# A change to a kernel

A Trainium2 kernel in Tile for eight cores. Each change is traced through the code before it is run; then its result is given, and at the end why.

## The inputs

From the reference program:

~~~python
D_MODEL = 1024
BATCH = 1
SEQ = 512
DEPTH = 1
ATT_HEADS = 8
ATT_HEAD_DIM = 64
ATT_WIDTH = ATT_HEADS * ATT_HEAD_DIM
ROPE_FRACTION_DIV = 4
ATT_ROPE_DIM = ATT_HEAD_DIM // ROPE_FRACTION_DIV
ROPE_THETA = 500000.0
IDX_HEADS = 4
IDX_DIM = 64
IDX_ROPE_DIM = IDX_DIM // ROPE_FRACTION_DIV
TOPK_MAX = 256
Q_BLOCK = 128
RET_HEADS = 4
RET_QK_DIM = 64
RET_V_DIM = 128
RET_QK_WIDTH = RET_HEADS * RET_QK_DIM
RET_V_WIDTH = RET_HEADS * RET_V_DIM
RET_CHUNK = 128
RET_THETA = 10000.0
MIX_WIDTH = ATT_WIDTH + RET_V_WIDTH
SPLITS = (ATT_WIDTH, ATT_WIDTH, ATT_WIDTH, ATT_WIDTH,
          IDX_HEADS * IDX_DIM, IDX_DIM, IDX_HEADS,
          RET_QK_WIDTH, RET_QK_WIDTH, RET_V_WIDTH, RET_V_WIDTH)
IN_WIDTH = 4 * ATT_WIDTH + IDX_HEADS * IDX_DIM + IDX_DIM + IDX_HEADS + 2 * RET_QK_WIDTH + 2 * RET_V_WIDTH
EPS = 1e-6
kernel_name = "hymba_dsa_retention_gated_layer"
_drawn_inputs = setup_float32
def setup_float32(seed: int = 0) -> dict:
    key = jax.random.key(0)
    kx, kg, kin, kout, kf = jax.random.split(key, 5)
    x = jax.random.normal(kx, (BATCH, SEQ, D_MODEL), jnp.float32)
    norm_gain = 1.0 + 0.02 * jax.random.normal(kg, (DEPTH, D_MODEL), jnp.float32)
    w_in = jax.random.normal(kin, (DEPTH, D_MODEL, IN_WIDTH), jnp.float32) * (D_MODEL ** -0.5)
    w_out = jax.random.normal(kout, (DEPTH, MIX_WIDTH, D_MODEL), jnp.float32) * (MIX_WIDTH ** -0.5)
    final_gain = 1.0 + 0.02 * jax.random.normal(kf, (D_MODEL,), jnp.float32)
    return {"x": x, "norm_gain": norm_gain, "w_in": w_in, "w_out": w_out, "final_gain": final_gain}
def setup_float32(seed=0):
    import zlib
    import numpy as np
    out = dict(_drawn_inputs(seed))
    spreads = {}
    factors = {'norm_gain': 2.987, 'final_gain': 2.874}
    for name, (base, spread) in spreads.items():
        noise = np.random.default_rng([zlib.crc32(name.encode()), seed]).standard_normal(out[name].shape)
        drawn = base * np.exp(spread * noise) if base else spread * noise
        out[name] = __import__('jax').numpy.asarray(drawn.astype(out[name].dtype))
    for name, factor in factors.items():
        out[name] = (out[name] * factor).astype(out[name].dtype)
    return out
def setup_inputs():
    return {k: jnp.asarray(v).astype(jnp.bfloat16) for k, v in setup_float32(0).items()}
~~~

## The kernel

This version passes the check below.

~~~python
import numpy as np
import ml_dtypes
import concourse.bass as bass
import concourse.tile as tile
from concourse import mybir
from concourse.libnrt import PhysicalAddress, get_dma_mask_from_physical, logical_to_physical_core_id
BF = mybir.dt.bfloat16
F32 = mybir.dt.float32
ALU = mybir.AluOpType
ACTF = mybir.ActivationFunctionType
AX = mybir.AxisListType
GROUPS = [list(range(8))]
PE, DVE, ACT = mybir.EngineType.PE, mybir.EngineType.DVE, mybir.EngineType.Activation
EPS = 1e-6
NEG = -1.0e36
def input_shard_spec():
    return {"x": (None, ("core_a", "core_b"), None)}
def _route(arm, rank):
    me = arm.logical % 8
    phys = logical_to_physical_core_id(arm.logical - me + rank, arm.node_id_4)
    pa = PhysicalAddress.from_phys(phys, node_id=arm.node_id_4)
    return me, pa, get_dma_mask_from_physical(arm.pa.phys, phys)
def _engines_from(arm, rank):
    phys = logical_to_physical_core_id(arm.logical - arm.logical % 8 + rank, arm.node_id_4)
    return bin(get_dma_mask_from_physical(phys, arm.pa.phys)).count("1")
def _tables():
    def ang(pos, half, theta):
        inv = 1.0 / (theta ** (np.arange(half, dtype=np.float64) / half))
        return pos[None, :].astype(np.float64) * inv[:, None]
    gam = 1.0 - 2.0 ** (-5.0 - np.arange(4, dtype=np.float64))
    per = np.zeros((8, 128, 1536), np.float32)
    pf = np.zeros((8, 128, 34), np.float32)
    for c in range(8):
        s = c % 2
        own = np.arange(64 * c, 64 * c + 64)
        sib = np.arange(64 * (c ^ 1), 64 * (c ^ 1) + 64)
        tok = np.concatenate([own, sib])
        a = ang(tok, 8, 500000.0)
        cosA = np.ones((128, 128)); sinA = np.zeros((128, 128))
        for h in range(2):
            cosA[h * 64:h * 64 + 8] = np.cos(a); cosA[h * 64 + 8:h * 64 + 16] = np.cos(a)
            sinA[h * 64:h * 64 + 8] = -np.sin(a); sinA[h * 64 + 8:h * 64 + 16] = np.sin(a)
        b = ang(tok, 32, 10000.0)
        c64 = np.concatenate([np.cos(b), np.cos(b)], 0)
        s64 = np.concatenate([-np.sin(b), np.sin(b)], 0)
        per[c, :, 0:128] = cosA
        ao = a[:, :64].T
        for hl in range(2):
            q = slice(hl * 64, hl * 64 + 64)
            pf[c, q, 0:8] = np.cos(ao); pf[c, q, 8:16] = np.cos(ao)
            pf[c, q, 16:24] = -np.sin(ao); pf[c, q, 24:32] = np.sin(ao)
        pf[c, :, 32] = np.tile(np.where(own + 1 < 128, 2.0 * (own + 1) - 512, -257.0), 2)
        per[c, :, 128:256] = sinA
        for hh in range(2):
            dec = (gam[2 * s + hh] ** (256.0 - tok)) * 0.125
            per[c, hh * 64:hh * 64 + 64, 256:384] = c64 * dec
            per[c, hh * 64:hh * 64 + 64, 384:512] = s64 * dec
            for blk in range(2):
                dq = gam[2 * blk + hh] ** (own - 256.0)
                per[c, hh * 64:hh * 64 + 64, 512 + blk * 64:576 + blk * 64] = c64[:, :64] * dq
                per[c, hh * 64:hh * 64 + 64, 640 + blk * 64:704 + blk * 64] = s64[:, :64] * dq
        for u in range(2):
            key = (16 * np.arange(2)[:, None, None] + 64 * np.arange(8)[None, :, None] + 32 * u
                   + np.arange(16)[None, None, :]).reshape(-1)
            tiny = ((0x0D80 - key).astype(np.uint16)).view(ml_dtypes.bfloat16).astype(np.float32)
            per[c, u * 64:u * 64 + 64, 768:1024] = np.where(key[None, :] <= own[:, None], tiny[None, :], NEG)
        for ss in range(2):
            for p in range(4):
                R = 2 * p + ss
                key = np.concatenate([64 * R + np.arange(64), 64 * (R ^ 1) + np.arange(64)])
                per[c, :, 1024 + ss * 256 + p * 64:1024 + ss * 256 + p * 64 + 64] = key[:, None] <= own[None, :]
    st = np.zeros((128, 512), np.float32)
    for h in range(2):
        for d in range(16):
            st[h * 64 + (d + 8) % 16, h * 64 + d] = 1.0
        for d in range(64):
            st[h * 64 + (d + 32) % 64, 128 + h * 64 + d] = 1.0
    st[:, 256:384] = np.eye(128)
    for r in range(128):
        st[r, 384 + r % 64] = 1.0
        st[r, 448 + r % 64] = 1.0
    return per.astype(ml_dtypes.bfloat16), st.astype(ml_dtypes.bfloat16), pf
def kernel(tc, ins, outs):
    nc = tc.nc
    x = ins["x"][0]
    w_in = ins["w_in"][0]
    w_out = ins["w_out"][0]
    gain = ins["norm_gain"]
    fgain = ins["final_gain"]
    out = outs[0][0]
    per_np, st_np, pf_np = _tables()
    per_d = nc.inline_tensor(per_np, name="per_core")
    st_d = nc.inline_tensor(st_np, name="stat_bf")
    pf_d = nc.inline_tensor(pf_np, name="per_core_f")
    pid = nc.sync.partition_id()
    s = pid % 2
    with tc.sbuf_pool(name="sb", bufs=1) as sb, tc.psum_pool(name="ps", bufs=1) as pp, \
            tc.sbuf_pool(name="wk", bufs=4) as wk, tc.manual_schedule():
        def T(shape, dt, name, pool=None, **kw):
            return (pool or sb).tile(shape, dt, name=name, **kw)
        def bank(name, tag, dt=F32, cols=512, parts=128):
            return pp.tile([parts, cols], dt, name=name, tag=tag, bufs=(3 if tag == "W" else 1))
        nc.scalar.preload_act_table(ACTF.Exp)
        x_sb = T([128, 1024], BF, "x_sb")
        nc.sync.dma_start(out=x_sb[0:64, :], in_=x[bass.ds(s * 64, 64), :])
        stat = T([128, 512], BF, "stat")
        nc.scalar.dma_start(out=stat[:], in_=st_d[:, :])
        g8 = T([8, 128], BF, "g8")
        nc.scalar.dma_start(out=g8[:], in_=gain.rearrange("o (a p) -> (o a) p", p=128))
        def wview(lo, n):
            return w_in[:, bass.ds(lo, n)].rearrange("(a p) c -> p a c", p=128)
        widx = T([128, 8, 324], BF, "widx")
        for g in range(2):
            nc.sync.dma_start(out=widx[:, g * 4:g * 4 + 4, :], in_=wview(2048, 324)[:, g * 4:g * 4 + 4, :])
        pf = T([128, 34], F32, "pf")
        nc.sync.dma_start(out=pf[:], in_=pf_d[bass.ds(pid, 1), :, :].rearrange("o p f -> (o p) f"))
        nc.sync.dma_start(out=x_sb[64:128, :], in_=x[bass.ds(64 - s * 64, 64), :])
        wk_a = T([128, 8, 256], BF, "wk_a")
        nc.sync.dma_start(out=wk_a[:], in_=wview(s * 256 + 512, 256))
        wv_a = T([128, 8, 256], BF, "wv_a")
        nc.sync.dma_start(out=wv_a[:], in_=wview(s * 256 + 1024, 256))
        per = T([128, 1536], BF, "per")
        nc.sync.dma_start(out=per[:], in_=per_d[bass.ds(pid, 1), :, :].rearrange("o p f -> (o p) f"))
        wk_r = T([128, 8, 128], BF, "wk_r")
        nc.sync.dma_start(out=wk_r[:], in_=wview(s * 128 + 2628, 128))
        wv_r = T([128, 8, 256], BF, "wv_r")
        wq_a = T([128, 8, 512], BF, "wq_a")
        wq_r = T([128, 8, 256], BF, "wq_r")
        wg = T([128, 2, 8, 256], BF, "wg")
        wo = T([128, 8, 1024], BF, "wo")
        fg = T([128, 512], BF, "fg")
        wov = w_out.rearrange("(a p) c -> p a c", p=128)
        def loads_after_ki(after):
            nc.gpsimd.tensor_copy(wv_r[0:1, 0, 0:1], after)
            nc.sync.dma_start(out=wv_r[:], in_=wview(s * 256 + 2884, 256))
            nc.sync.dma_start(out=wq_a[:], in_=wview(0, 512))
            nc.sync.dma_start(out=wq_r[:], in_=wview(2372, 256))
        def loads_after_kv(after):
            nc.gpsimd.tensor_copy(wg[0:1, 0, 0, 0:1], after)
            nc.sync.dma_start(out=wg[:, 0, :, :], in_=wview(s * 256 + 1536, 256))
            nc.sync.dma_start(out=wg[:, 1, :, :], in_=wview(s * 256 + 3396, 256))
            for hf in range(2):
                nc.sync.dma_start(out=fg[hf * 64:hf * 64 + 64, :],
                                  in_=fgain[hf * 512:hf * 512 + 512].unsqueeze(0).broadcast_to([64, 512]))
            nc.sync.dma_start(out=wo[:, 0:4, :], in_=wov[:, 0:4, :])
        def loads_after_gates(after):
            nc.gpsimd.tensor_copy(wo[0:1, 4, 0:1], after)
            nc.sync.dma_start(out=wo[:, 4:8, :], in_=wov[:, 4:8, :])
        pA, pR = stat[:, 0:128], stat[:, 128:256]
        ident = stat[:, 256:384]
        LL = stat[:, 384:512]
        IIb = stat[:, 384:448]
        cosA, sinA = per[:, 0:128], per[:, 128:256]
        cosKR, sinKR = per[:, 256:384], per[:, 384:512]
        cosQR, sinQR = per[:, 512:640], per[:, 640:768]
        ibias = per[:, 768:1024]
        maskT = per[:, 1024:1536].rearrange("q (s p r) -> q s p r", s=2, p=4)
        ki_all = T([128, 8, 2, 64], BF, "ki_all")
        kv_all = T([128, 8, 516], BF, "kv_all")
        kr_all = T([128, 8, 384], BF, "kr_all")
        fin_all = T([128, 8, 512], BF, "fin_all")
        sg = T([128, 8, 64], BF, "sg")
        warm = T([128, 512], BF, "warm")
        nc.vector.memset(warm[:], 0.0)
        nc.vector.memset(fin_all[:], 0.0)
        nc.vector.memset(sg[:], 0.0)
        mhalf = T([128, 4], F32, "mhalf")
        nc.gpsimd.memset(mhalf[:], -0.5)
        eps_c = T([128, 1], F32, "eps_c")
        nc.gpsimd.memset(eps_c[:], EPS)
        ones = T([128, 128], BF, "ones")
        nc.gpsimd.memset(ones[:], 1.0)
        qabd = T([128, 4, 128], BF, "qabd")
        nc.gpsimd.memset(qabd[:], 0.0)
        qrbd = T([128, 2, 128], BF, "qrbd")
        nc.gpsimd.memset(qrbd[:], 0.0)
        Bf = T([128, 8, 64], BF, "Bf")
        nc.gpsimd.memset(Bf[:], 0.0)
        top = T([128, 2, 64], F32, "top")
        nc.gpsimd.memset(top[:], -3.0e38)
        IIIIt = T([128, 128], F32, "IIII")
        nc.gpsimd.tensor_copy(IIIIt[:], LL)
        II, IIII = IIIIt[:, 0:64], IIIIt[:]
        swt = T([128, 128], F32, "swapf")
        for o in range(2):
            nc.gpsimd.tensor_copy(swt[:, o * 64:o * 64 + 64], ident[:, 64 - o * 64:128 - o * 64])
        swapf = swt[:]
        coll = tc.collective(replica_groups=GROUPS, shared_outs=[ki_all[:], kr_all[:], kv_all[:], sg[:], fin_all[:]], sems=6)
        cc = coll.__enter__()
        sem_ki, sem_kr, sem_kv, sem_g, *sem_f = cc.sems
        pwarm = bank("pwarm", "O")
        def keep_warm(n):
            for i in range(n):
                nc.tensor.matmul(pwarm[:], lhsT=warm[:, 0:128], rhs=warm[:], start=True, stop=True)
        keep_warm(8)
        pgt = bank("pgt", "S3", BF, 512)
        nc.tensor.transpose(pgt[:, 0:8], g8[:], ident[0:8, 0:8])
        gT = T([128, 8], F32, "gT")
        nc.vector.tensor_copy(gT[:], pgt[:, 0:8])
        xrt = [bank(f"xrt{g}", f"S{g}", BF, 512) for g in range(2)]
        for j in range(8):
            nc.tensor.transpose(xrt[j // 4][:, j % 4 * 64:j % 4 * 64 + 64], x_sb[0:64, j * 128:j * 128 + 128], ident[0:64, 0:64])
        keep_warm(3)
        junk = T([128, 1024], BF, "junk")
        ss = T([128, 1], F32, "ss")
        ms = T([128, 1], F32, "ms")
        rstd = T([128, 1], F32, "rstd")
        own, sib = slice(0, 64), slice(64, 128)
        nc.scalar.activation(junk[own, :], x_sb[own, :], ACTF.Square, accum_out=ss[own, :])
        xg = T([128, 8, 64], F32, "xg")
        uhl = T([128, 8, 2, 64], BF, "uhl")
        for g in range(2):
            q = slice(g * 4, g * 4 + 4)
            nc.vector.tensor_tensor(xg[:, q, :], xrt[g][:, 0:256].rearrange("p (a t) -> p a t", a=4),
                                    gT[:, q].unsqueeze(2).broadcast_to([128, 4, 64]), ALU.mult)
            nc.scalar.copy(uhl[:, q, 0, :], xg[:, q, :])
        nc.vector.tensor_scalar(ms[own, :], ss[own, :], 1.0 / 1024, EPS, ALU.mult, ALU.add)
        nc.gpsimd.tensor_tensor(rstd[own, :], ms[own, :], mhalf[own, 0:1], ALU.pow)
        for g in range(2):
            q = slice(g * 4, g * 4 + 4)
            nc.vector.tensor_tensor(uhl[:, q, 1, :], xg[:, q, :], uhl[:, q, 0, :], ALU.subtract)
        nc.scalar.activation(junk[sib, :], x_sb[sib, :], ACTF.Square, accum_out=ss[sib, :])
        pzk = bank("pzk", "S2")
        pzq = bank("pzq", "W")
        for a in range(8):
            w = uhl[:, a, :, :].rearrange("p h t -> p (h t)")
            nc.tensor.matmul(pzk[:, 0:68], lhsT=w, rhs=widx[:, a, 256:324], start=(a == 0), stop=(a == 7))
        for a in range(8):
            w = uhl[:, a, :, :].rearrange("p h t -> p (h t)")
            nc.tensor.matmul(pzq[:, 0:256], lhsT=w, rhs=widx[:, a, 0:256], start=(a == 0), stop=(a == 7))
        pdd = bank("pdd", "S3")
        nc.tensor.matmul(pdd[:, 0:1], lhsT=IIII[0:64, :], rhs=rstd[own, :], start=True, stop=True)
        rdd = T([128, 1], F32, "rdd")
        nc.vector.tensor_copy(rdd[:], pdd[:, 0:1])
        DII = T([128, 64], F32, "DII")
        nc.vector.tensor_scalar(DII[:], II, rdd[:], None, ALU.mult)
        def irope(z, n, nm):
            zr = T([128, n, 2, 64], F32, "zr" + nm)
            t1 = T([128, n, 16], F32, "t1" + nm)
            t2 = T([128, n, 16], F32, "t2" + nm)
            nc.vector.tensor_tensor(t1[:], z[:, :, 0:16], pf[:, 0:16].unsqueeze(1).broadcast_to([128, n, 16]), ALU.mult)
            for j in range(2):
                nc.vector.tensor_tensor(t2[:, :, j * 8:j * 8 + 8], z[:, :, 8 - j * 8:16 - j * 8],
                                        pf[:, 16 + j * 8:24 + j * 8].unsqueeze(1).broadcast_to([128, n, 8]), ALU.mult)
            for u in range(2):
                nc.scalar.copy(zr[:, :, u, 16:64], z[:, :, 16:64])
                nc.vector.tensor_tensor(zr[:, :, u, 0:16], t1[:], t2[:], ALU.add)
            return zr
        nc.vector.tensor_scalar(ms[sib, :], ss[sib, :], 1.0 / 1024, EPS, ALU.mult, ALU.add)
        nc.gpsimd.tensor_tensor(rstd[sib, :], ms[sib, :], mhalf[sib, 0:1], ALU.pow)
        keep_warm(3)
        zk_i = irope(pzk[:, 0:64].rearrange("p (h d) -> p h d", h=1), 1, "k")
        pki = bank("pki", "S0")
        nc.tensor.matmul(pki[:, 0:64], lhsT=zk_i[:, 0, :, :].rearrange("p u d -> p (u d)"), rhs=DII[:], start=True, stop=True)
        xs = T([128, 1024], BF, "xs")
        nc.vector.tensor_scalar(xs[:], x_sb[:], rstd[:], None, ALU.mult)
        zw = T([128, 4], F32, "zw")
        nc.scalar.copy(zw[:], pzk[:, 64:68])
        ki_s = T([128, 2, 64], BF, "ki_s")
        nc.scalar.copy(ki_s[:, 0, :], pki[:, 0:64])
        nc.vector.tensor_tensor(ki_s[:, 1, :], pki[:, 0:64], ki_s[:, 0, :], ALU.subtract)
        cc.remote_dma_broadcast_einops(ki_all[:], ki_s[:], remote_sem=sem_ki, repeat="R p h f -> S p R h f")
        loads_after_ki(ki_s[0:1, 1, 0:1])
        zq_i = irope(pzq[:, 0:256].rearrange("p (h d) -> p h d", h=4), 4, "q")
        uT = T([128, 8, 128], BF, "uT")
        for g in range(2):
            pt = bank(f"xt{g}", "W", BF, 512)
            for j in range(4):
                nc.tensor.transpose(pt[:, j * 128:(j + 1) * 128], xs[:, (g * 4 + j) * 128:(g * 4 + j + 1) * 128], ident)
            nc.vector.tensor_tensor(uT[:, g * 4:g * 4 + 4, :], pt[:].rearrange("p (a t) -> p a t", a=4),
                                    gT[:, g * 4:g * 4 + 4].unsqueeze(2).broadcast_to([128, 4, 128]), ALU.mult)
        keep_warm(2)
        qs = T([128, 4, 64], BF, "qs")
        for g in range(2):
            pqi = bank(f"pqi{g}", f"S{1 + 2 * g}")
            for h in range(2):
                nc.tensor.matmul(pqi[:, h * 64:h * 64 + 64], lhsT=zq_i[:, 2 * g + h, :, :].rearrange("p u d -> p (u d)"),
                                 rhs=II, start=True, stop=True)
            qf = qs[:, 2 * g:2 * g + 2, :].rearrange("p h t -> p (h t)")
            nc.scalar.copy(qf, pqi[:, 0:128])
            nc.vector.tensor_tensor(qf[64:128, :], pqi[64:128, 0:128], qf[64:128, :], ALU.subtract)
        pwi = bank("pwi", "S2")
        nc.tensor.matmul(pwi[:, 0:4], lhsT=IIII, rhs=zw[:], start=True, stop=True)
        wi = T([128, 4], F32, "wi")
        nc.vector.tensor_copy(wi[:], pwi[:, 0:4])
        cc.wait_inc(sem_ki, 16, acquire=[ki_all[:]])
        rl = T([128, 4, 256], F32, "rl")
        sc = T([128, 256], F32, "sc")
        for g in range(2):
            pss = bank(f"pss{g}", f"S{2 * g}")
            for j in range(2):
                for u in range(2):
                    for hl in range(2):
                        nc.tensor.matmul(pss[u * 64:u * 64 + 64, j * 256:j * 256 + 256], lhsT=qs[:, 2 * g + j, :],
                                         rhs=ki_all[:, :, hl, u * 32:u * 32 + 32].rearrange("q R (v i) -> q v R i", v=2), start=(hl == 0), stop=(hl == 1))
            for j in range(2):
                h = 2 * g + j
                nc.scalar.activation(rl[:, h, :], pss[:, j * 256:j * 256 + 256], ACTF.Relu)
                nc.vector.scalar_tensor_tensor(sc[:], rl[:, h, :], wi[:, h:h + 1], ibias if h == 0 else sc[:], ALU.mult, ALU.add)
        ROUNDS = 7
        scv = sc[:].rearrange("q (v k) -> q v k", v=2)
        sw = T([128, 2, 128], F32, "sw")
        for k in range(ROUNDS):
            src = scv if k == 0 else sw[:]
            for v in range(2):
                nc.vector.max(top[:, v, k * 8:k * 8 + 8], src[:, v, :])
            if k < ROUNDS - 1:
                for v in range(2):
                    nc.vector.match_replace(sw[:, v, :], top[:, v, k * 8:k * 8 + 8], src[:, v, :], -3.0e38)
        m1 = T([128, 2, 2, 32], F32, "m1")
        for j, op in enumerate((ALU.max, ALU.min)):
            nc.vector.tensor_tensor(m1[:, j, :, :].rearrange("q a b -> q (a b)"), top[:, 0, :], top[:, 1, ::-1], op)
        m2 = [T([128, 64], F32, f"m2{i}") for i in range(2)]
        for j, op in enumerate((ALU.min, ALU.max)):
            nc.vector.tensor_tensor(m2[0][:, j * 32:j * 32 + 32], m1[:, j, 0, :], m1[:, j, 1, :], op)
        cur = 0
        for st in (16, 8, 4, 2, 1):
            a = m2[cur][:].rearrange("q (n t s) -> q n t s", t=2, s=st)
            o = m2[1 - cur][:].rearrange("q (n t s) -> q n t s", t=2, s=st)
            for j, op in enumerate((ALU.max, ALU.min)):
                nc.vector.tensor_tensor(o[:, :, j, :], a[:, :, 0, :], a[:, :, 1, :], op)
            cur = 1 - cur
        mid = m2[cur]
        def b4(ap, n, w):
            return ap.unsqueeze(1).broadcast_to([128, n, w])
        full = slice(0, 128)
        halves = [slice(0, 64), slice(64, 128)]
        v3 = lambda ap, n: ap.rearrange("p (h t) -> p h t", h=n)
        def rope(eng, o_list, z, zr, cos, sin, n, w, nm):
            a1 = T([128, n, w], F32, nm + "a")
            a2 = T([128, n, w], F32, nm + "b")
            c = b4(cos, n, w) if n > 1 and len(cos.shape) == 2 else cos
            sn = b4(sin, n, w) if n > 1 and len(sin.shape) == 2 else sin
            eng.tensor_tensor(a1[:], z, c, ALU.mult)
            eng.tensor_tensor(a2[:], zr, sn, ALU.mult)
            for o, q in o_list:
                eng.tensor_tensor(o, a1[q], a2[q], ALU.add)
        def project(ps, o, w, n, rhs):
            for blk in range(n):
                for a in range(8):
                    nc.tensor.matmul(ps[:, o + blk * rhs:o + blk * rhs + rhs], lhsT=w[:, a, blk * 128:blk * 128 + 128],
                                     rhs=uT[:, a, 0:rhs], start=(a == 0), stop=(a == 7))
        def take(ps, n, scale, nm):
            z = T([128, n], BF, "z" + nm)
            nc.scalar.mul(z[:], ps, scale) if scale != 1.0 else nc.scalar.copy(z[:], ps)
            return z
        def rotate(z, n, perm, nm):
            pz = bank("pz" + nm, "W")
            nc.tensor.matmul(pz[:, 0:n], lhsT=perm, rhs=z[:], start=True, stop=True)
            zr = T([128, n], BF, "zr" + nm)
            nc.scalar.copy(zr[:], pz[:, 0:n])
            return zr
        def project_rows(ps, w):
            for a in range(8):
                nc.tensor.matmul(ps, lhsT=uT[:, a, :], rhs=w[:, a, :], start=(a == 0), stop=(a == 7))
        pay = T([128, 516], BF, "pay")
        payv = pay[:, 256:516].rearrange("p (h d) -> p h d", h=4)
        nc.gpsimd.memset(payv[:, :, 64:65], 2.0)
        pay_r = T([128, 384], BF, "pay_r")
        psk = bank("psk", "W")
        project(psk, 0, wk_a, 2, 128)
        zk = take(psk[:, 0:256], 256, 1.0, "k")
        psv = bank("psv", "W")
        project_rows(psv[:, 0:256], wv_a)
        nc.scalar.copy(payv[:, :, 0:64], psv[:, 0:256].rearrange("p (h d) -> p h d", h=4))
        zkro = rotate(zk, 256, pA, "k")
        rope(nc.gpsimd, [(v3(pay[:, 0:256], 2), full)], v3(zk[:], 2), v3(zkro[:], 2), cosA, sinA, 2, 128, "rk")
        cc.remote_dma_broadcast_einops(kv_all[:], pay[:], remote_sem=sem_kv, repeat="R p f -> S p R f")
        pskr = bank("pskr", "W")
        project(pskr, 0, wk_r, 1, 128)
        zkr = take(pskr[:, 0:128], 128, 1.0, "kr")
        psvr = bank("psvr", "W")
        project_rows(psvr[:, 0:256], wv_r)
        nc.scalar.copy(pay_r[:, 128:384], psvr[:, 0:256])
        zkrr = rotate(zkr, 128, pR, "kr")
        rope(nc.gpsimd, [(v3(pay_r[:, 0:128], 1), full)], v3(zkr[:], 1), v3(zkrr[:], 1), v3(cosKR, 1), v3(sinKR, 1), 1, 128, "rkr")
        cc.remote_dma_broadcast_einops(kr_all[:], pay_r[:], remote_sem=sem_kr, repeat="R p f -> S p R f")
        loads_after_kv(pay_r[0:1, 0:1])
        psq = bank("psq", "W")
        project(psq, 0, wq_a, 4, 64)
        zq = take(psq[:, 0:256], 256, 0.125, "q")
        psqr = bank("psqr", "W")
        project(psqr, 0, wq_r, 2, 64)
        zqr = take(psqr[:, 0:128], 128, 1.0, "qr")
        keep_warm(2)
        zqro = rotate(zq, 256, pA, "q")
        rope(nc.gpsimd, [(qabd[q, :, i * 64:i * 64 + 64], q) for i, q in enumerate(halves)], v3(zq[:], 4),
             v3(zqro[:], 4), cosA[:, 0:64], sinA[:, 0:64], 4, 64, "rq")
        zqrr = rotate(zqr, 128, pR, "qr")
        rope(nc.gpsimd, [(qrbd[q, :, i * 64:i * 64 + 64], q) for i, q in enumerate(halves)], v3(zqr[:], 2),
             v3(zqrr[:], 2), v3(cosQR, 2), v3(sinQR, 2), 2, 64, "rqr")
        gA = T([128, 2, 4, 64], BF, "gA")
        def gates(half):
            psg = bank(f"psg{half}", "W")
            project(psg, 0, wg[:, half, :, :], 2, 128)
            th = T([128, 256], F32, f"th{half}")
            nc.scalar.activation(th[:], psg[:, 0:256], ACTF.Tanh, scale=0.5)
            return psg, th
        def gate_mul(half, psg, th):
            for o in (1, 0):
                v = lambda ap: ap.rearrange("p (b o t) -> p b o t", b=2, o=2)[:, :, o, :]
                nc.vector.scalar_tensor_tensor(gA[:, o, 2 * half:2 * half + 2, :], v(th[:]), 1.0, v(psg[:, 0:256]), ALU.add, ALU.mult)
        def share_gates():
            sgv = sg[:].rearrange("p (h x b) t -> p x h b t", h=2, x=2)
            for arm in tc.SwitchCoreId([mybir.EngineType.Pool], n=128):
                me, pa, mask = _route(arm, arm.logical % 8 ^ 1)
                assert _engines_from(arm, me ^ 1) == 16
                for h in range(2):
                    cc.remote_dma(sgv[:, me % 2, h, :, :], gA[:, 1, 2 * h:2 * h + 2, :], remote_sem=sem_g, pid=pa.pnc,
                                  routing_id=pa.rid, dma_engine_mask=mask)
                nc.gpsimd.tensor_copy(sgv[:, me % 2, :, :, :], gA[:, 0, :, :].rearrange("p (h b) t -> p h b t", h=2))
            loads_after_gates(gA[0:1, 0, 0, 0:1])
            cc.wait_inc(sem_g, 32, acquire=[sg[:]])
        mixT = T([128, 8, 64], BF, "mixT")
        ST = []
        def ret_scores(sh):
            if True:
                pr = bank(f"pr{sh}", f"S{sh}")
                for p in range(4):
                    nc.tensor.matmul(pr[:, p * 128:p * 128 + 128], lhsT=kr_all[:, 2 * p + sh, 0:128], rhs=qrbd[:, sh, :],
                                     start=True, stop=True)
                st_ = T([128, 4, 2, 64], BF, f"st{sh}")
                nc.vector.tensor_tensor(st_[:], pr[:].rearrange("q (p h r) -> q p h r", p=4, h=2),
                                        maskT[:, sh, :, :].unsqueeze(2).broadcast_to([128, 4, 2, 64]), ALU.mult)
                ST.append(st_)
        def ret_values():
            pyr = bank("pyr", "W")
            for h in range(4):
                for p in range(4):
                    nc.tensor.matmul(pyr[h // 2 * 64:h // 2 * 64 + 64, h % 2 * 128:h % 2 * 128 + 128], lhsT=ST[h // 2][:, p, h % 2, :],
                                     rhs=kr_all[:, 2 * p + h // 2, 128 + (h % 2) * 128:256 + (h % 2) * 128],
                                     start=(p == 0), stop=(p == 3))
            return pyr
        def ret_norm(pyr):
            ssr = T([128, 2], F32, "ssr")
            for h in range(2):
                nc.scalar.activation(junk[:, 0:128], pyr[:, h * 128:h * 128 + 128], ACTF.Square, accum_out=ssr[:, h:h + 1])
            rr = T([128, 2], F32, "rr")
            nc.gpsimd.tensor_scalar(ssr[:], ssr[:], 4.0 / 128, 4.0 * EPS, ALU.mult, ALU.add)
            nc.gpsimd.tensor_tensor(rr[:], ssr[:], mhalf[:, 0:2], ALU.pow)
            return rr
        def ret_scale(pyr, rr):
            yr = T([128, 2, 128], BF, "yr")
            for h in range(2):
                nc.scalar.activation(yr[:, h, :], pyr[:, h * 128:h * 128 + 128], ACTF.Copy, scale=rr[:, h:h + 1])
            return yr
        def ret_mix(yr):
            pyt = bank("pyt", "W", BF, 256)
            for h in range(2):
                nc.tensor.transpose(pyt[:, h * 128:h * 128 + 128], yr[:, h, :], ident)
            nc.vector.tensor_tensor(mixT[:, 4:8, :].rearrange("p (b a) t -> p a b t", a=2),
                                    pyt[:].rearrange("p (a b t) -> p a b t", a=2, b=2), sg[:, 4:8, :].rearrange("p (b a) t -> p a b t", a=2), ALU.mult)
        kvs = kv_all[:].rearrange("q (p s) f -> q s p f", s=2)
        Bs = T([128, 8, 64], BF, "Bs")
        def start_scores(b):
            t = bank(f"S{b}", f"S{b}")
            nc.tensor.matmul(t[:], lhsT=qabd[:, b, :], rhs=kvs[:, b // 2, :, (b % 2) * 128:(b % 2) * 128 + 128],
                             start=True, stop=False)
            return t
        def start_keys(b, tag="W"):
            st = bank(f"st{b}", tag)
            for p in range(4):
                nc.tensor.matmul(st[:, p * 128:p * 128 + 128], lhsT=kvs[:, b // 2, p, (b % 2) * 128:(b % 2) * 128 + 128],
                                 rhs=qabd[:, b, :], start=(p == 0), stop=False)
            return st
        def mask(thr):
            for u in range(2):
                q = slice(u * 64, u * 64 + 64)
                nc.vector.tensor_scalar(Bf[q, :, u * 32:u * 32 + 32].rearrange("q R (v i) -> q R v i", v=2),
                                        sc[q, :].rearrange("q (v R i) -> q R v i", v=2, i=16), thr[q, :], -1.0e30,
                                        ALU.is_lt, ALU.mult)
            for o in range(2):
                nc.scalar.copy(Bs[:].rearrange("q (p o) j -> q p o j", o=2)[:, :, o, :],
                               Bf[:].rearrange("q (p o) j -> q p o j", o=2)[:, :, 1 - o, :])
        po = []
        def residual():
            po[:] = [bank("po", "O") if not po else po[0]]
            for hf in range(2):
                nc.tensor.matmul(po[0][hf * 64:hf * 64 + 64, :], lhsT=ident[:, 0:64], rhs=x_sb[:, hf * 512:hf * 512 + 512],
                                 start=True, stop=False)
        def oproj(a, stop=False):
            for hf in range(2):
                nc.tensor.matmul(po[0][hf * 64:hf * 64 + 64, :], lhsT=mixT[:, a, :], rhs=wo[:, a, hf * 512:hf * 512 + 512],
                                 start=False, stop=stop)
        bad_i = T([1, 1], mybir.dt.int32, "bad_i")
        nthr = T([128, 1], F32, "nthr")
        cs = T([128, 1], F32, "cs")
        ce = T([128, 1], F32, "ce")
        def count_signs():
            nc.scalar.mul(nthr[:], thr[:], -1.0)
            nc.scalar.activation(junk[:, 0:256], sc[:], ACTF.Sign, bias=nthr[:], accum_out=cs[:])
        def count_rows():
            pc = bank("pc", "S0")
            nc.tensor.matmul(pc[:, 0:1], lhsT=IIII, rhs=cs[:], start=True, stop=True)
            nc.vector.tensor_tensor(ce[:], pc[:, 0:1], pf[:, 32:33], ALU.subtract)
        def count_all():
            pe2 = bank("pe2", "S0")
            nc.tensor.matmul(pe2[0:1, 0:1], lhsT=ce[:], rhs=ce[:], start=True, stop=True)
            nc.vector.tensor_copy(bad_i[:], pe2[0:1, 0:1])
        def attention(S, SK, first):
            dg, PT, PY, yn = [], [], [], []
            def masked(b):
                B = (Bs if b // 2 else Bf)[:].rearrange("q R j -> q (R j)")
                nc.tensor.matmul(S[b][:], lhsT=LL, rhs=B, start=False, stop=True)
                nm = T([128, 1], F32, "nm", wk)
                nc.vector.tensor_reduce(nm[:], S[b][:], AX.X, ALU.max, negate=True)
                d = T([128, 128], BF, "dg", wk)
                (nc.gpsimd if first else nc.vector).tensor_scalar(d[:], ident, nm[:], None, ALU.mult)
                dg.append(d)
            def by_keys(b):
                B = (Bs if b // 2 else Bf)[:].rearrange("q (p o) j -> q p (o j)", o=2)
                for p in range(4):
                    nc.tensor.matmul(SK[b][:, p * 128:p * 128 + 128], lhsT=B[:, p, :], rhs=LL, start=False, stop=False)
            def expo(b):
                st = SK[b]
                for p in range(4):
                    nc.tensor.matmul(st[:, p * 128:p * 128 + 128], lhsT=ones[:], rhs=dg[b][:], start=False, stop=(p == 3))
                t = T([128, 4, 2, 64], BF, "PT", wk)
                nc.scalar.activation(t[:].rearrange("q p h r -> q (p h r)"), st[:], ACTF.Exp)
                PT.append(t)
            def values(b):
                py = bank(f"py{b}", f"S{b}")
                PY.append(py)
                for hh in range(2):
                    q = slice(hh * 64, hh * 64 + 64)
                    for p in range(4):
                        v = 256 + ((b % 2) * 2 + hh) * 65
                        nc.tensor.matmul(py[q, 0:65], lhsT=PT[b][:, p, hh, :], rhs=kvs[:, b // 2, p, v:v + 65],
                                         start=(p == 0), stop=(p == 3))
                ri = T([128, 1], F32, "ri", wk)
                nc.vector.reciprocal(ri[:], py[:, 64:65])
                t = T([128, 64], BF, "yn", wk)
                nc.vector.tensor_scalar(t[:], py[:, 0:64], ri[:], None, ALU.mult)
                yn.append(t)
                return b
            def mix(b):
                pm = PY[b][:, 128:192]
                for hh in range(2):
                    q = slice(hh * 64, hh * 64 + 64)
                    nc.tensor.matmul(pm[q, :], lhsT=yn[b][q, :], rhs=IIb[q, :], start=True, stop=True)
                nc.vector.tensor_tensor(mixT[:, b, :], pm, sg[:, b, :], ALU.mult)
            masked(0)
            masked(1)
            by_keys(0)
            masked(2)
            masked(3)
            if first:
                g0 = gates(0)
            expo(0)
            if first:
                g1 = gates(1)
                gate_mul(0, *g0)
                gate_mul(1, *g1)
                share_gates()
            SK.append(start_keys(1))
            by_keys(1)
            expo(1)
            if first:
                cc.wait_inc(sem_kr, 16, acquire=[kr_all[:]])
                ret_scores(0)
                ret_scores(1)
            SK.append(start_keys(2))
            by_keys(2)
            expo(2)
            SK.append(start_keys(3))
            by_keys(3)
            expo(3)
            values(0)
            values(1)
            if first:
                pyr = ret_values()
                rr = ret_norm(pyr)
            values(2)
            values(3)
            if first:
                yr = ret_scale(pyr, rr)
            for b in range(4):
                mix(b)
            residual()
            for a in range(3):
                oproj(a)
            if first:
                ret_mix(yr)
                count_rows()
                count_all()
            for a in range(3, 8):
                oproj(a, a == 7)
        keep_warm(9)
        psw = bank("psw", "W")
        nc.tensor.matmul(psw[:, 0:64], lhsT=swapf, rhs=mid[:], start=True, stop=True)
        cc.wait_inc(sem_kv, 16, acquire=[kv_all[:]])
        S = [start_scores(b) for b in range(4)]
        SK = [start_keys(0)]
        M = T([128, 64], F32, "M")
        nc.vector.tensor_tensor(M[:], mid[:], psw[:, 0:64][:, ::-1], ALU.max)
        thr = T([128, 1], F32, "thr")
        nc.vector.tensor_reduce(thr[:], M[:], AX.X, ALU.min)
        nc.vector.tensor_scalar(thr[:], thr[:], -1.0e35, None, ALU.max)
        mask(thr)
        count_signs()
        attention(S, SK, True)
        nc.scalar.preload_act_table(ACTF.Sqrt)
        bad = nc.values_load(bad_i[:], engines=[PE, DVE, ACT], min_val=0, max_val=1 << 30)
        with tc.If(bad > 0):
            A = T([128, 128], F32, "A")
            sa = T([128, 256], F32, "sa")
            for k in range(16):
                src = sc if k == 0 else sa
                nc.vector.max(A[:, k * 8:k * 8 + 8], src[:])
                if k < 15:
                    nc.vector.match_replace(sa[:], A[:, k * 8:k * 8 + 8], src[:], -3.0e38)
            psw2 = bank("psw2", "W")
            nc.tensor.matmul(psw2[:, 0:128], lhsT=swapf, rhs=A[:], start=True, stop=True)
            M2 = T([128, 128], F32, "M2")
            nc.vector.tensor_tensor(M2[:], A[:], psw2[:, 0:128][:, ::-1], ALU.max)
            thr2 = T([128, 1], F32, "thr2")
            nc.vector.tensor_reduce(thr2[:], M2[:], AX.X, ALU.min)
            nc.vector.tensor_scalar(thr2[:], thr2[:], -1.0e35, None, ALU.max)
            mask(thr2)
            attention([start_scores(b) for b in range(4)], [start_keys(0)], False)
            nc.scalar.preload_act_table(ACTF.Sqrt)
        hs = T([128, 1], F32, "hs")
        nc.scalar.activation(junk[:, 0:512], po[0][:], ACTF.Square, accum_out=hs[:])
        hf_ = T([128, 512], F32, "hfg")
        nc.vector.tensor_tensor(hf_[:], po[0][:], fg[:], ALU.mult)
        pss_ = bank("pfin", "W")
        nc.tensor.matmul(pss_[:, 0:1], lhsT=IIII, rhs=hs[:], start=True, stop=True)
        hm = T([128, 1], F32, "hm")
        nc.scalar.activation(hm[:], pss_[:, 0:1], ACTF.Sqrt, bias=eps_c[:], scale=1.0 / 1024)
        hr = T([128, 1], F32, "hr")
        nc.vector.reciprocal(hr[:], hm[:])
        fin = T([128, 512], BF, "fin")
        cols = [slice(0, 320), slice(320, 512)]
        nc.vector.tensor_scalar(fin[:, cols[0]], hf_[:, cols[0]], hr[:], None, ALU.mult)
        nc.scalar.activation(fin[:, cols[1]], hf_[:, cols[1]], ACTF.Copy, scale=hr[:])
        for arm in tc.SwitchCoreId([mybir.EngineType.Pool], n=128):
            me, pa, mask = _route(arm, 0)
            for c, sem in zip(cols, sem_f):
                if me:
                    cc.remote_dma(fin_all[:, me, c], fin[:, c], remote_sem=sem, pid=pa.pnc, routing_id=pa.rid, dma_engine_mask=mask)
                else:
                    cc.wait_inc(sem, sum(_engines_from(arm, r) for r in range(1, 8)), acquire=[fin_all[:, :, c]])
        coll.__exit__(None, None, None)
        ov = out.rearrange("(R r) (h f) -> h r R f", r=64, h=2)
        engs = (nc.sync, nc.scalar)
        for hf, eng in enumerate(engs):
            eng.dma_start(out=ov[hf][:, 0, :], in_=fin[hf * 64:hf * 64 + 64, :])
        for c in cols:
            for hf, eng in enumerate(engs):
                eng.dma_start(out=ov[hf][:, 1:8, c], in_=fin_all[hf * 64:hf * 64 + 64, 1:8, c])
~~~

## The check

Each version is built for the chip and then run in the instruction-level simulator with its race detector on. The run must end, and the outputs must be finite and agree with the reference within bounds. A version can fail by a data race, a semaphore race, a deadlock, NaN or inf, wrong values, a read of memory that it has not written, or a refusal by the build. The simulator fills memory that was never written with NaN and refuses most reads of bytes that still belong to an earlier tile. Tile gives a tile its slot at its first write; tiles of one tag take their slots in the order in which the code first writes them, while other ready work may be reordered; a deadlock over slots is found when the kernel is built.

## Change 1, to the kernel above

~~~diff
--- before.py
+++ after.py
@@ -142,10 +142,10 @@
             for hf in range(2):
                 nc.sync.dma_start(out=fg[hf * 64:hf * 64 + 64, :],
                                   in_=fgain[hf * 512:hf * 512 + 512].unsqueeze(0).broadcast_to([64, 512]))
-            nc.sync.dma_start(out=wo[:, 0:4, :], in_=wov[:, 0:4, :])
+            nc.sync.dma_start(out=wo[:, 0:5, :], in_=wov[:, 0:5, :])
         def loads_after_gates(after):
-            nc.gpsimd.tensor_copy(wo[0:1, 4, 0:1], after)
-            nc.sync.dma_start(out=wo[:, 4:8, :], in_=wov[:, 4:8, :])
+            nc.gpsimd.tensor_copy(wo[0:1, 5, 0:1], after)
+            nc.sync.dma_start(out=wo[:, 5:8, :], in_=wov[:, 5:8, :])
         pA, pR = stat[:, 0:128], stat[:, 128:256]
         ident = stat[:, 256:384]
         LL = stat[:, 384:512]
@@ -415,7 +415,7 @@
         ST = []
         def ret_scores(sh):
             if True:
-                pr = bank(f"pr{sh}", f"S{sh}")
+                pr = bank(f"pr{sh}", f"S{sh + 1}")
                 for p in range(4):
                     nc.tensor.matmul(pr[:, p * 128:p * 128 + 128], lhsT=kr_all[:, 2 * p + sh, 0:128], rhs=qrbd[:, sh, :],
                                      start=True, stop=True)
@@ -452,8 +452,8 @@
                                     pyt[:].rearrange("p (a b t) -> p a b t", a=2, b=2), sg[:, 4:8, :].rearrange("p (b a) t -> p a b t", a=2), ALU.mult)
         kvs = kv_all[:].rearrange("q (p s) f -> q s p f", s=2)
         Bs = T([128, 8, 64], BF, "Bs")
-        def start_scores(b):
-            t = bank(f"S{b}", f"S{b}")
+        def start_scores(b, tag=None):
+            t = bank(f"S{b}", tag or f"S{b}")
             nc.tensor.matmul(t[:], lhsT=qabd[:, b, :], rhs=kvs[:, b // 2, :, (b % 2) * 128:(b % 2) * 128 + 128],
                              start=True, stop=False)
             return t
@@ -474,14 +474,19 @@
                                Bf[:].rearrange("q (p o) j -> q p o j", o=2)[:, :, 1 - o, :])
         po = []
         def residual():
-            po[:] = [bank("po", "O") if not po else po[0]]
-            for hf in range(2):
-                nc.tensor.matmul(po[0][hf * 64:hf * 64 + 64, :], lhsT=ident[:, 0:64], rhs=x_sb[:, hf * 512:hf * 512 + 512],
-                                 start=True, stop=False)
-        def oproj(a, stop=False):
-            for hf in range(2):
-                nc.tensor.matmul(po[0][hf * 64:hf * 64 + 64, :], lhsT=mixT[:, a, :], rhs=wo[:, a, hf * 512:hf * 512 + 512],
-                                 start=False, stop=stop)
+            po[:] = po or [bank("po0", "O"), bank("po1", "S3")]
+            for c in range(2):
+                for hf in range(2):
+                    o = hf * 512 + c * 256
+                    nc.tensor.matmul(po[c][hf * 64:hf * 64 + 64, 0:256], lhsT=ident[:, 0:64], rhs=x_sb[:, o:o + 256],
+                                     start=True, stop=False)
+        def oproj(rows, last=False):
+            for c in range(2):
+                for a in rows:
+                    for hf in range(2):
+                        o = hf * 512 + c * 256
+                        nc.tensor.matmul(po[c][hf * 64:hf * 64 + 64, 0:256], lhsT=mixT[:, a, :], rhs=wo[:, a, o:o + 256],
+                                         start=False, stop=last and a == rows[-1])
         bad_i = T([1, 1], mybir.dt.int32, "bad_i")
         nthr = T([128, 1], F32, "nthr")
         cs = T([128, 1], F32, "cs")
@@ -490,16 +495,18 @@
             nc.scalar.mul(nthr[:], thr[:], -1.0)
             nc.scalar.activation(junk[:, 0:256], sc[:], ACTF.Sign, bias=nthr[:], accum_out=cs[:])
         def count_rows():
-            pc = bank("pc", "S0")
+            pc = bank("pc", "O")
             nc.tensor.matmul(pc[:, 0:1], lhsT=IIII, rhs=cs[:], start=True, stop=True)
             nc.vector.tensor_tensor(ce[:], pc[:, 0:1], pf[:, 32:33], ALU.subtract)
         def count_all():
-            pe2 = bank("pe2", "S0")
+            pe2 = bank("pe2", "O")
             nc.tensor.matmul(pe2[0:1, 0:1], lhsT=ce[:], rhs=ce[:], start=True, stop=True)
             nc.vector.tensor_copy(bad_i[:], pe2[0:1, 0:1])
         def attention(S, SK, first):
             dg, PT, PY, yn = [], [], [], []
             def masked(b):
+                if not first:
+                    S.append(start_scores(b, "W" if b == 3 else None))
                 B = (Bs if b // 2 else Bf)[:].rearrange("q R j -> q (R j)")
                 nc.tensor.matmul(S[b][:], lhsT=LL, rhs=B, start=False, stop=True)
                 nm = T([128, 1], F32, "nm", wk)
@@ -519,7 +526,7 @@
                 nc.scalar.activation(t[:].rearrange("q p h r -> q (p h r)"), st[:], ACTF.Exp)
                 PT.append(t)
             def values(b):
-                py = bank(f"py{b}", f"S{b}")
+                py = bank(f"py{b}", f"S{b}" if b < 3 else "W")
                 PY.append(py)
                 for hh in range(2):
                     q = slice(hh * 64, hh * 64 + 64)
@@ -546,45 +553,46 @@
             masked(3)
             if first:
                 g0 = gates(0)
+                count_rows()
             expo(0)
             if first:
                 g1 = gates(1)
                 gate_mul(0, *g0)
                 gate_mul(1, *g1)
                 share_gates()
+                count_all()
             SK.append(start_keys(1))
             by_keys(1)
             expo(1)
+            values(0)
+            SK.append(start_keys(2))
+            by_keys(2)
+            expo(2)
             if first:
                 cc.wait_inc(sem_kr, 16, acquire=[kr_all[:]])
                 ret_scores(0)
                 ret_scores(1)
-            SK.append(start_keys(2))
-            by_keys(2)
-            expo(2)
             SK.append(start_keys(3))
             by_keys(3)
             expo(3)
-            values(0)
             values(1)
+            values(2)
             if first:
                 pyr = ret_values()
-                rr = ret_norm(pyr)
-            values(2)
             values(3)
             if first:
+                rr = ret_norm(pyr)
+            mix(0)
+            mix(1)
+            residual()
+            mix(2)
+            mix(3)
+            if first:
                 yr = ret_scale(pyr, rr)
-            for b in range(4):
-                mix(b)
-            residual()
-            for a in range(3):
-                oproj(a)
+            oproj([0, 1, 2])
             if first:
                 ret_mix(yr)
-                count_rows()
-                count_all()
-            for a in range(3, 8):
-                oproj(a, a == 7)
+            oproj([3, 4, 5, 6, 7], True)
         keep_warm(9)
         psw = bank("psw", "W")
         nc.tensor.matmul(psw[:, 0:64], lhsT=swapf, rhs=mid[:], start=True, stop=True)
@@ -592,10 +600,9 @@
         S = [start_scores(b) for b in range(4)]
         SK = [start_keys(0)]
         M = T([128, 64], F32, "M")
-        nc.vector.tensor_tensor(M[:], mid[:], psw[:, 0:64][:, ::-1], ALU.max)
+        nc.vector.scalar_tensor_tensor(M[:], mid[:], -1.0e35, psw[:, 0:64][:, ::-1], ALU.max, ALU.max)
         thr = T([128, 1], F32, "thr")
         nc.vector.tensor_reduce(thr[:], M[:], AX.X, ALU.min)
-        nc.vector.tensor_scalar(thr[:], thr[:], -1.0e35, None, ALU.max)
         mask(thr)
         count_signs()
         attention(S, SK, True)
@@ -617,22 +624,24 @@
             nc.vector.tensor_reduce(thr2[:], M2[:], AX.X, ALU.min)
             nc.vector.tensor_scalar(thr2[:], thr2[:], -1.0e35, None, ALU.max)
             mask(thr2)
-            attention([start_scores(b) for b in range(4)], [start_keys(0)], False)
+            attention([], [start_keys(0)], False)
             nc.scalar.preload_act_table(ACTF.Sqrt)
-        hs = T([128, 1], F32, "hs")
-        nc.scalar.activation(junk[:, 0:512], po[0][:], ACTF.Square, accum_out=hs[:])
+        hs = T([128, 2], F32, "hs")
         hf_ = T([128, 512], F32, "hfg")
-        nc.vector.tensor_tensor(hf_[:], po[0][:], fg[:], ALU.mult)
         pss_ = bank("pfin", "W")
-        nc.tensor.matmul(pss_[:, 0:1], lhsT=IIII, rhs=hs[:], start=True, stop=True)
+        for c in range(2):
+            w = slice(c * 256, c * 256 + 256)
+            nc.scalar.activation(junk[:, w], po[c][:, 0:256], ACTF.Square, accum_out=hs[:, c:c + 1])
+            nc.vector.tensor_tensor(hf_[:, w], po[c][:, 0:256], fg[:, w], ALU.mult)
+            nc.tensor.matmul(pss_[:, 0:1], lhsT=IIII, rhs=hs[:, c:c + 1], start=(c == 0), stop=(c == 1))
         hm = T([128, 1], F32, "hm")
         nc.scalar.activation(hm[:], pss_[:, 0:1], ACTF.Sqrt, bias=eps_c[:], scale=1.0 / 1024)
         hr = T([128, 1], F32, "hr")
         nc.vector.reciprocal(hr[:], hm[:])
         fin = T([128, 512], BF, "fin")
-        cols = [slice(0, 320), slice(320, 512)]
-        nc.vector.tensor_scalar(fin[:, cols[0]], hf_[:, cols[0]], hr[:], None, ALU.mult)
-        nc.scalar.activation(fin[:, cols[1]], hf_[:, cols[1]], ACTF.Copy, scale=hr[:])
+        nc.vector.tensor_scalar(fin[:, 0:320], hf_[:, 0:320], hr[:], None, ALU.mult)
+        nc.scalar.activation(fin[:, 320:512], hf_[:, 320:512], ACTF.Copy, scale=hr[:])
+        cols = [slice(0, 256), slice(256, 512)]
         for arm in tc.SwitchCoreId([mybir.EngineType.Pool], n=128):
             me, pa, mask = _route(arm, 0)
             for c, sem in zip(cols, sem_f):
~~~

### Trace

1. The hunks in order.
 - `loads_after_kv` loads wo rows 0:5; `loads_after_gates` touches `wo[0:1, 5, 0:1]` and loads 5:8.
 - `ret_scores`: tags S1 and S2 in place of S0 and S1.
 - `start_scores` gains a `tag`.
 - `residual`/`oproj`: two PSUM tiles, po0 (tag O) and po1 (tag S3), 256 columns each.
 - `count_rows`/`count_all`: pc and pe2 move from S0 to O, and are called earlier.
 - `masked` calls `start_scores` in the second pass, with b=3 on W.
 - `values(3)` moves to W; the order inside `attention` changes.
 - M folds in the -1e35 clamp.
 - The tail reads po[c], hs becomes [128,2], and `cols` is 0:256 and 256:512 for the sends.

2. wo. Rows 0:5 and 5:8 cover 0:8 with no gap. The touch at row 5 lies inside the second load, so that load follows the Pool copy. `oproj` with a=0..7 reads loaded rows only. Closed.

3. PSUM size: W has 3 banks, O and S0..S3 one each, 8 in all. No tag is added, so the space is unchanged.

4. Slots of tag O in write order: pwarm, pc, pe2, po0. pwarm's last write is `keep_warm(9)`, before the first `attention`; no `keep_warm` follows. pc is written after gates(0) and read by the DVE subtract; pe2 takes the bank after that, read by the copy into `bad_i`; then po0. In the second pass `po[:] = po or [...]` keeps the tiles. Each release has its reader earlier in the code. `ce` needs `cs`, from `count_signs()` before `attention`. Closed.

5. Tag S0: xrt0, pki, pss0, S0, py0. py0 is written at `values(0)`, after `expo(1)`. S0's last reader is the reduce in `masked(0)`, so it is free. py0 is read until `mix(0)`, and nothing else takes S0 in this pass. Closed.

6. Tag S1: S1, then pr0, then py1. pr0 is read by the `st_` multiply, and py1 comes at `values(1)`, after it. Tag S2: S2, pr1, py2, likewise. S1 and S2 were last read by the reduces in `masked(1)` and `masked(2)`. Closed.

7. Tag S3: S3, then po1 in `residual()`. S3's last reader is the reduce in `masked(3)`. Closed for pass one.

8. Tag W, three slots, first pass: psw, SK0, psg0, psg1, st1, st2, st3, pyr, py3, pyt. psw is read by M. SK0's last reader is expo(0). psg0 and psg1 are read by `gate_mul`. At psg1 the earlier tiles are psw (done), SK0 (expo(0) done), psg0. st1 takes a slot freed by SK0 or psg0. pyr is written after values(2) and read by ret_norm and ret_scale; py3 is written in `values(3)` and read by `mix(3)`; pyt follows ret_scale. Live together: pyr, py3, pyt, three at most, with st3 already exped before pyr. Does in-order PE block? pyr needs one of three slots, whose holders st1..st3 were read by ACT exps issued earlier. Closed.

9. Does `gates(0)` before `count_rows` make a cycle on the queues? PE runs psg0, pc, then expo(0)'s matmuls; pc waits only for cs on ACT, where Sign was issued before tanh and Exp. ACT order is nthr mul, Sign, the Bs copies, tanh, Exp. pe2 on PE follows the 16 gates(1) matmuls; DVE's `ce` was issued after the masked reduces and before the gate_mul operations. No operation waits on a later one. `share_gates` on Pool waits for sem_g from the sibling, whose sends come before its own wait, and DVE's gate_mul precedes them. `count_all`'s DVE copy does not depend on `share_gates`. Closed.

10. Second pass, with real slots. S list: `masked(b)` appends `start_scores(b)`, so S[b] exists. SK0 is on W, allocated first as `[start_keys(0)]`. Tags: S0 held py0, last read at mix(0); free. S1 held py1 and S2 py2; free. b=3 uses W because po1 holds S3 until the tail. W in pass two: psw2 (read by M2), SK0, S3-on-W, st1, st2, st3, py3. At st1: psw2 done, S[3] read by the reduce. py0 follows S0, py1 follows S1, py2 follows S2. Each precedes its reader in order; pfin follows later. Closed. dg, PT, nm, ri and yn rotate through `wk` with bufs=4, four of each per pass.

11. wk order in pass one: yn0 from `values(0)`, then yn1, yn2, yn3, used by mix; four live, four slots. PT0 is read by values(0). Closed.

12. `residual` in pass two: po0 and po1 are restarted with start=True. Accumulation bits: the Trainium skill's PSUM page says a `first_mm` clears the bank on the quadrants written. po[c] for hf=0 writes partitions 0:64 and hf=1 writes 64:128, so the two groups lie in different quadrants. c=0 and c=1 are different banks. `oproj` then accumulates. Closed.

13. In `mix`, pm is PY[b][:, 128:192] and its start=True clears the bits of the whole bank × quadrant, but py columns 0:65 were finished and are data only. In `values` each hh uses its own quadrants. For W's py3 the bank is [128,512] F32; the shapes match.

14. Columns of po: o = hf*512 + c*256, for c=1, hf=1: 768:1024. Partition half hf, columns c*256 + i, so global column hf*512 + c*256 + i. The tail's hf_ window c*256 and fg window w agree: fg's half hf holds fgain[hf*512 + ...]. Closed.

15. `hs` accumulators: pss_ adds hs[:,0] with start at c=0 and stop at c=1, one region [:,0:1]; IIII sums both partition halves. Total equals the old. `junk[:, w]` widths match. Does the W allocation of pfin precede its write? It follows the If; earlier W tiles are finished.

16. M: `scalar_tensor_tensor(M, mid, -1e35, psw reversed, max, max)`: max(max(mid,-1e35),psw), then min over columns. min of max(x,-1e35) equals max(min x,-1e35). One PSUM tensor input, legal for VectorE. psw's reversed read is unchanged. Closed.

17. The values load. `bad_i` is written once in pass one by DVE; PE, DVE and ACT load it after attention. The earlier write only lengthens the gap. Closed.

18. The sends. `fin` is written in two pieces, 0:320 by DVE and 320:512 by ACT; the sends use 0:256 and 256:512. The second send depends on both pieces, tracked per tile by overlap: its columns 256:512 meet both 0:320 and 320:512. Receiver: `cc.wait_inc(sem, sum(...), acquire=[fin_all[:, :, c]])`, counts unchanged; the senders' slices equal the acquired ones. The output stores loop over the same `cols`, 1:8, and cover 0:512. Row 0 comes from `fin`. Closed.

19. Does the kr wait move safely? `cc.wait_inc(sem_kr, ...)` now follows expo(2) but still precedes `ret_scores`, its first reader; `ret_values` is later. ST is filled before `ret_values`. `rr` is computed after `values(3)`, before `ret_scale`. mixT rows 4:8 are written by `ret_mix` before `oproj([3..7])`, and rows 0..3 by mix. `junk[:, 0:128]` shared on ACT is tracked. Closed.

20. Does the second pass rewrite mixT 4:8? No; they persist, and `oproj` reads them again. PE reading mixT rows 0..3 after the DVE mix is tracked. Inside the If, tiles first written there (S on W, py) are released inside, while po1 spans it, as po0 did before.

21. Forecast: no fault found. The riskiest access is po1 on S3 across the If; it is closed by `start_scores(b, "W" if b == 3 else None)` and `py` on W for b=3, which leave S3 to po1 alone.

Verdict before the run: it passes the check (chance of passing: 82 in 100).

### Result

The version passed the check.

## Why change 1 passed

A near version deadlocked:

~~~text
concourse.bass_interp.DeadlockException: Deadlock detected!
Tile pr0_1080 (needed by I-1081, InstMatmult from kernel.py::420) is waiting for a slot of tag 'S0' of pool 'ps' (bufs=1); all of that tag's slots are held by py0_1051.
If the tiles on a line above must be live at the same time, raise bufs= for their tag or give some of them another tag.
Core 0, ins I-1082, InstMatmult from kernel.py::420 deadlocked waiting for instruction I-1081, InstMatmult from kernel.py::420 to start in instruction I-1082
Core 0, ins I-1083, InstMatmult from kernel.py::420 deadlocked waiting for instruction I-1082, InstMatmult from kernel.py::420 to start in instruction I-1083
[cut]
~~~

From that version to this one:

~~~diff
--- before.py
+++ after.py
@@ -416,5 +416,5 @@
         def ret_scores(sh):
             if True:
-                pr = bank(f"pr{sh}", f"S{sh}")
+                pr = bank(f"pr{sh}", f"S{sh + 1}")
                 for p in range(4):
                     nc.tensor.matmul(pr[:, p * 128:p * 128 + 128], lhsT=kr_all[:, 2 * p + sh, 0:128], rhs=qrbd[:, sh, :],
~~~

The tightest place is tag `S0`, one bank since `bufs` is 1 for every tag but W. The change moves `values(0)` ahead of `ret_scores`, so `py0` takes `S0` early and keeps it: `mix(0)` still writes and reads `PY[b][:, 128:192]`, and it stands after `ret_scores` and `ret_values`.

The line that keeps it right is `bank(f"pr{sh}", f"S{sh + 1}")`. `pr0` takes S1 and `pr1` takes S2. Their previous holders, the score tiles `S[1]` and `S[2]` (one head pair each), were last read by the reduces in `masked(1)` and `masked(2)`. `py1` and `py2` follow, once the `st_` multiplies have read `pr0` and `pr1`.

The near version differs only in that line, with `f"S{sh}"`. Its message says `pr0_1080` waits for `S0`, all held by `py0_1051`. `py0` is freed only after `mix(0)`, whose matmuls come later on TensorE than the blocked one, so neither moves.

In the starting kernel `S{sh}` was safe, because `values(0)` came after both `ret_scores` calls.

The rule follows from the statement on Tile slots under "The check", and the message shows it: a one-slot tag must be released before its next tile's first write. The near version yields no program.

On a chip. No chip run of this version is shown, and a pass in the simulator leaves that open.

The trace in hindsight. Steps 5 and 6 decided it: `py0` keeps S0 until `mix(0)`, and `pr0`, `pr1` fit between the scores and `py1`, `py2`.

Step 9 is false twice. "ACT order is nthr mul, Sign, the Bs copies, tanh, Exp": `mask(thr)` precedes `count_signs()`, so the Bs copies come first. "`share_gates` on Pool waits for sem_g from the sibling": `wait_inc` by default executes nothing and holds no engine; later accesses of `sg` wait. Neither changes its finding.

Step 18's "tracked per tile" rests on unprinted builder behaviour. Step 21 ranks po1 riskiest; the near run shows `pr0` on S0. The pass settles the doubts over W and O slots: a deadlock over slots is found when the kernel is built.

To carry over. When a change under `tc.manual_schedule()` moves a tile's first write earlier on a one-slot PSUM tag, list every tile of that tag from there to the moved tile's last read; any other tile first written in between needs another bank, or a place outside that span, if that last read waits for work that stands behind its write on the same engine, as with `mix(0)` here.
